# A change to a kernel

A Trainium2 kernel in Tile. Each change is traced through the code before it is run; then its result is given, and at the end why.

## The inputs

From the reference program:

~~~python
D_MODEL = 1024
BATCH = 1
SEQ = 2048
DEPTH = 1
D_MIX = D_MODEL
NORM_EPS = 1e-6
GLA_HEADS = 4
GLA_DK = 64
GLA_DV = 128
GLA_KW = GLA_HEADS * GLA_DK
GLA_VW = GLA_HEADS * GLA_DV
GLA_GATE_RANK = 16
GLA_TAU = 16.0
GLA_CHUNK = 64
RWKV_HEAD = 64
RWKV_W = D_MIX - GLA_VW
RWKV_HEADS = RWKV_W // RWKV_HEAD
RWKV_DECAY_RANK = 64
RWKV_A_RANK = 64
RWKV_GN_EPS = 64e-5
GLA_SPLITS = (GLA_KW, GLA_KW, GLA_VW, GLA_GATE_RANK, GLA_VW)
RWKV_SHIFT_SPLITS = (RWKV_W, RWKV_W, RWKV_W, RWKV_DECAY_RANK, RWKV_A_RANK)
GLA_IN = sum(GLA_SPLITS)
RWKV_SHIFT_W = sum(RWKV_SHIFT_SPLITS)
RWKV_IN = RWKV_SHIFT_W + RWKV_W
IN_WIDTH = GLA_IN + RWKV_IN
GRID_W = 64
CTX_LEN = 256
N_MIXERS = 3
MIX_SHORTCONV = 0
MIX_HYENA = 1
MIX_ATTN = 2
CONV_W = 3
EPS = 1e-6
HY_ORDER = 2
HY_EMB = 33
HY_BANDS = (HY_EMB - 1) // 2
HY_FILTER_HIDDEN = 64
HY_FAST_DECAY = 0.3
HY_SLOW_DECAY = 1.5
HY_TARGET = 1e-2
HEAD_DIM = 128
N_Q_HEADS = D_MODEL // HEAD_DIM
N_KV_HEADS = 2
AXIS_DIM = HEAD_DIM // 2
def setup_inputs(seed=0):
    out = dict(first_inputs(seed))
    for name, value in second_inputs(seed + 1).items():
        if name != "x":
            out[name + "_2"] = value
    return out
def setup_inputs(seed=0):
    import zlib
    import numpy as np
    out = dict(_drawn_inputs(seed))
    spreads = {}
    factors = {'gla_gate_bias': 3.004,
     'rwkv_w_up': 3.572,
     'rwkv_a0': 3.399,
     'rwkv_k_k': 2.676,
     'rwkv_ln_w': 2.889,
     'rwkv_ln_b': 6.505,
     'ada_b_2': 3.568,
     'norm_g_2': 4.091}
    for name, (base, spread) in spreads.items():
        noise = np.random.default_rng([zlib.crc32(name.encode()), seed]).standard_normal(out[name].shape)
        drawn = base * np.exp(spread * noise) if base else spread * noise
        out[name] = jnp.asarray(drawn.astype(out[name].dtype))
    for name, factor in factors.items():
        out[name] = (out[name] * factor).astype(out[name].dtype)
    return out
~~~

## The kernel

This version passes the check below. Parts that the changes do not touch are left out, as marked.

~~~python
import itertools
from contextlib import ExitStack
import concourse.bass as bass
import concourse.tile as tile
from concourse import mybir
from concourse._compat import with_exitstack
F32 = mybir.dt.float32
F32R = mybir.dt.float32r
BF16 = mybir.dt.bfloat16
I32 = mybir.dt.int32
U32 = mybir.dt.uint32
AF = mybir.ActivationFunctionType
OP = mybir.AluOpType
AX = mybir.AxisListType
PSUM = bass.MemoryType.PSUM
DRAM = bass.MemoryType.DRAM
T, D = 2048, 1024
KD = D // 128
NB, TB = 4, 512
NE, CAP = 16, 256
SB, EV, AHEAD = 3, 3, 2
HALF = 21
EPS = 1e-6
fills = itertools.count()
def fill(pool, n):
    name = f"fill{next(fills)}"
    pool.tile([128, n], F32, name=name, tag=name)
def bcast_rows(ap, n):
    return bass.AP(tensor=ap.tensor, offset=ap.offset, ap=[[0, 128], [1, n]])
@with_exitstack
def block_kernel(ctx: ExitStack, tc: tile.TileContext, A: dict, out: bass.AP, dbg=None, upto=99):
    nc = tc.nc
    dbg = dbg or {}
    x = A["x"].rearrange("b t d -> (b t) d")
    out = out.rearrange("b t d -> (b t) d")
    const = ctx.enter_context(tc.tile_pool(name="const", bufs=1))
    dram = ctx.enter_context(tc.tile_pool(name="dram", bufs=1, space=DRAM))
    wp = ctx.enter_context(tc.tile_pool(name="wp", bufs=2))
    ji = const.tile([128, 128], F32)
    nc.gpsimd.iota(ji, pattern=[[1, 128]], base=0, channel_multiplier=-1,
                   allow_small_or_imprecise_dtypes=True)
    ident = const.tile([128, 128], F32)
    nc.vector.tensor_scalar(ident, ji, 0.0, None, op0=OP.is_equal)
    mhalf = const.tile([128, 1], F32)
    nc.vector.memset(mhalf, -0.5)
    def rsqrt(dst, src):
        nc.gpsimd.tensor_tensor(dst, src, mhalf.to_broadcast(list(src.shape)), op=OP.pow)
    def wsplit(src, a, pool=wp, n=512, bufs=3, eng=nc.vector):
        raw = pool.tile([128, a, n // a], F32, name="wraw", tag="wraw", bufs=bufs)
        nc.sync.dma_start(raw, src)
        hi = pool.tile([128, a, n // a], F32R, name="whi", tag="whi", bufs=bufs)
        nc.scalar.activation(hi, raw, AF.Copy)
        lo = pool.tile([128, a, n // a], F32R, name="wlo", tag="wlo", bufs=bufs)
        eng.tensor_tensor(lo, raw, hi, op=OP.subtract)
        return hi, lo
    turns_lo = itertools.cycle((nc.gpsimd, nc.vector))
    def wparts(w, c0, k4):
        return wsplit(w[k4 * 128:k4 * 128 + 512, c0:c0 + 128].rearrange("(k p) c -> p k c", p=128), 4,
                      eng=next(turns_lo))
    def dense(ps, rhs, tick, parts):
        for k4 in range(0, KD, 4):
            hi, lo = parts()
            for k in range(4):
                rh, rl = rhs(k4 + k)
                nc.tensor.matmul(ps, hi[:, k, :], rh, start=(k4 + k == 0), stop=False)
                nc.tensor.matmul(ps, hi[:, k, :], rl, start=False, stop=False)
                nc.tensor.matmul(ps, lo[:, k, :], rh, start=False, stop=(k4 + k == KD - 1))
            tick()
    def row(pool, src, name, **kw):
        t = pool.tile([128, D], F32, name=name, **kw)
        nc.sync.dma_start(t, bcast_rows(src, D))
        return t
    sc = const.tile([128, 8], F32)
    fill(const, 24)
    ones = const.tile([128, 1], F32R)
    nc.scalar.activation(ones, mhalf, AF.Copy, scale=-2.0)
    def modulation(chunks, acc_tile, row_tile, bank):
        for c in chunks:
            acc = acc_tile()
            cols = slice(c * 512, c * 512 + 512)
            for k in range(KD):
                raw = wp.tile([128, 512], F32, name="araw", tag="wraw", bufs=3)
# ... lines 83 to 88 left out
            hi = wp.tile([128, 512], F32R, name="ahi", tag="whi", bufs=3)
            nc.scalar.activation(hi, acc, AF.Copy)
            lo = wp.tile([128, 512], F32R, name="alo", tag="wlo", bufs=3)
# ... lines 92 to 101 left out
    mx = dram.tile([12, 128, T], F32, name="mx")
    wa_d = dram.tile([2, 4, 128, T], F32, name="wa_d")
    gin = dram.tile([8, 128, T], F32, name="gin")
    gcs_d = dram.tile([2, 128, T], F32, name="gcs_d")
    gT = dram.tile([KD, 128, T], F32, name="gT")
    orow = dram.tile([T, D], F32, name="orow")
    mvec = [dram.tile([D], F32, name=f"mvec{i}") for i in range(6)]
    lat_d = dram.tile([T, D], F32, name="lat_d")
    hkeep = {}
    pstk = ctx.enter_context(ExitStack())
    psum = pstk.enter_context(tc.tile_pool(name="psum", bufs=1, space=PSUM))
    def pst(tag, shape, bufs=1):
        return psum.tile(shape, F32, name=tag, tag=tag, bufs=bufs)
    gps = ExitStack()
    with ExitStack() as hps:
        ra = ExitStack()
        cst = ra.enter_context(tc.tile_pool(name="cst", bufs=1))
        rp = ra.enter_context(tc.tile_pool(name="rp", bufs=1))
        hp = hps.enter_context(tc.tile_pool(name="hp", bufs=1, side="right"))
        heads1 = []
        done = [0]
        def norm_rows(src, t0, pool=hp, name="xr"):
            xr = pool.tile([128, D], F32, name=name, bufs=3)
            nc.sync.dma_start(xr, src[t0:t0 + 128])
            sq = hp.tile([128, D], BF16, name="sq", tag="ev", bufs=EV)
            ss = hp.tile([128, 2], F32, name="ss", bufs=2)
            nc.scalar.activation(sq, xr, AF.Square, accum_out=ss[:, 0:1])
            nc.vector.tensor_scalar(ss[:, 0:1], ss[:, 0:1], 1.0 / D, EPS, op0=OP.mult, op1=OP.add)
            rsqrt(ss[:, 1:2], ss[:, 0:1])
            return xr, ss[:, 1:2]
        nw_bc = hp.tile([128, D], F32)
# ... lines 133 to 135 left out
        def over_tokens():
            nw = rp.tile([1, D], F32, name="nw", tag="ar", bufs=3)
            nc.sync.dma_start(nw, A["norm_w"])
            one = rp.tile([1, 128], F32, name="one", tag="Ak", bufs=6)
            nc.vector.memset(one, 1.0)
            for c in range(0, D, 512):
                p = pst("mm", [128, 512], 2)
                nc.tensor.matmul(p, one, nw[:, c:c + 512], start=True, stop=True)
                nc.scalar.activation(nw_bc[:, c:c + 512], p, AF.Copy)
        def fetch(n=3, *where):
            if todo and len(ready) < n:
                xr, rs = norm_rows(x, todo.pop(0), *where)
                if len(todo) >= 4 * (NB - 1):
                    if len(todo) == 4 * NB - 1:
                        over_tokens()
                    nc.vector.scalar_tensor_tensor(xr, xr, rs, nw_bc, op0=OP.mult, op1=OP.mult)
                else:
                    nc.scalar.activation(xr, xr, AF.Copy, scale=rs)
                    nc.gpsimd.tensor_tensor(xr, xr, nw_bc, op=OP.mult)
                ready.append(xr)
# ... lines 156 to 159 left out
        def at(s, rank, step):
            plan.setdefault(s, []).append((rank, step))
        def tick():
            for _, step in sorted(plan.pop(slot[0], ()), key=lambda t: t[0]):
                step()
            slot[0] += 1
            for _ in range(2 if heads1 and done[0] < 4 else 0):
                next(heads1[0])
        def run(stages, s, rank):
            def step():
                d = next(stages, None)
                if d is not None:
                    at(slot[0] + d, rank, step)
                else:
                    chains[0] += rank == 0
            at(s, rank, step)
        hT = [hp.tile([128, KD, TB], F32R, name=f"hT{i}") for i in range(2)]
        for b, p in order:
            if p == "m":
                hkeep[b] = [dram.tile([128, KD, TB], F32, name=f"hk{b}{i}") for i in range(2)]
# ... lines 180 to 197 left out
        for (_, p), (_, after) in zip(order, order[1:] + [(0, "")]):
# ... lines 199 to 207 left out
        def parts():
            while len(wready) < AHEAD:
                piece = next(pieces, None)
                if piece is None:
                    break
                wready.append((piece, wparts(A["w_in"][0], *piece)))
            return wready.pop(0)
# ... lines 215 to 222 left out
        vrow = rp.tile([nv, 128], F32, name="vrow", tag="s", bufs=SB)
# ... lines 224 to 232 left out
        vc = const.tile([128, nv], F32)
        nc.vector.tensor_copy(vc, pv[:, :nv])
        def vcol(nme, i):
            return vc[:, col[nme] + i:col[nme] + i + 1]
        omu = cst.tile([128, 13], F32)
        nc.vector.tensor_scalar(omu, vc[:, :13], -1.0, 1.0, op0=OP.mult, op1=OP.add)
        half = cst.tile([128, 12], F32)
        nc.vector.tensor_scalar(half[:, 0:8], vc[:, 13:21], 0.5, None, op0=OP.mult)
        nc.vector.tensor_scalar(half[:, 8:12], vc[:, 25:29], 0.5, None, op0=OP.mult)
        oka = cst.tile([128, 4], F32)
        nc.vector.tensor_scalar(oka, half[:, 8:12], -1.0, 1.0, op0=OP.mult, op1=OP.add)
        pmod = rp.tile([128, 64], F32, name="pmod", tag="s", bufs=SB)
# ... lines 245 to 247 left out
        amask = cst.tile([128, 128], BF16)
# ... lines 249 to 251 left out
        first = hp.tile([128, 256], BF16)
        nc.vector.memset(first, 1.0)
        nc.vector.memset(first.rearrange("p (c t) -> p c t", t=64)[:, :, 0:1], 0.0)
        def sums(t):
            for o in (0, 256):
                h = t[:, o:o + 256]
                nc.vector.tensor_tensor_scan(h, first, h, 0.0, op0=OP.mult, op1=OP.add)
        hsel = cst.tile([128, 2], F32)
# ... lines 260 to 262 left out
        S = cst.tile([128, 4, 64], F32)
        TX = cst.tile([128, 2, 4, 4, 64], F32)
        LX = cst.tile([128, 1536], F32)
        PR = cst.tile([128, 136], F32)
        WP = cst.tile([128, 2, 4, 64], F32)
        carry = cst.tile([128, 13], F32)
        nc.gpsimd.memset(carry, 0.0)
        Ld = dram.tile([2, 2, 4, 4, 2, 32, 32], F32, name="Ld")
        Xd = dram.tile([2, 2, 2, 4, 4, 2, 32, 32], F32, name="Xd")
# ... lines 272 to 275 left out
        modulate = modulation(range(0, 4), lambda: hp.tile([128, 512], F32, name="acc"), lambda: ev(),
                              lambda: pst("mm", [128, 512], 2))
        def clear():
            nc.vector.memset(S, 0.0)
            nc.gpsimd.memset(TX, 0.0)
        at(6, 0, clear)
        def proj(c0, at=""):
            w = []
            def mine():
                piece, w = parts()
                assert piece[0] == c0
                return w
# ... lines 288 to 313 left out
            return ps
        def pair(c0, after=None):
            ps = [pst(("ss", "pu")[i], [128, TB]) if heads1 else pst("mm", [128, TB], 2) for i in range(2)]
            for k in range(KD):
# ... lines 318 to 334 left out
        raw = rp.tile([128, 512], F32, name="upr", tag="s", bufs=SB)
        nc.scalar.dma_start(raw[0:64], A["rwkv_w_up"][0])
        nc.scalar.dma_start(raw[64:128], A["rwkv_a_up"][0])
        up = [hp.tile([128, 512], F32R, name=f"up{i}") for i in range(2)]
        raw2 = rp.tile([128, 512], F32, name="gur", tag="s", bufs=SB)
# ... lines 340 to 342 left out
        gup = hp.tile([96, 256], F32R, name="gup")
        def prepare():
            nc.scalar.activation(up[0], raw, AF.Copy)
            nc.vector.tensor_sub(up[1], raw, up[0])
            nc.scalar.activation(gup, raw2[0:96, 0:256], AF.Copy)
            nc.vector.tensor_sub(raw2[64:96, 0:256], raw2[64:96, 0:256], gup[64:96])
            nc.scalar.activation(gup[64:96], raw2[64:96, 0:256], AF.Copy)
        at(3, 0, prepare)
        lnw_bc, lnb_bc = (cst.tile([128, 512], F32, name=n) for n in ("lnw", "lnb"))
        def norm_weights():
            nc.sync.dma_start(lnw_bc, bcast_rows(A["rwkv_ln_w"], 512))
            nc.sync.dma_start(lnb_bc, bcast_rows(A["rwkv_ln_b"], 512))
        at(8, 1, norm_weights)
        def ev(n=TB, dt=F32):
            return hp.tile([128, n], dt, name="ev", tag="ev", bufs=EV)
# ... lines 358 to 381 left out
        def decays(b, e):
            nc.scalar.activation(e[0:64], e[0:64], AF.Tanh)
            eh, el = (hp.tile([128, n], F32R, name=f"e{i}")[:, 0:TB] for i, n in enumerate((TB, TB + 120)))
# ... lines 385 to 403 left out
        def others(b, starts, after):
# ... lines 405 to 415 left out
            raw = wp.tile([128, KD, 16], F32, name="gwr", tag="wraw", bufs=3)
            nc.sync.dma_start(raw, A["w_in"][0][:, 1024:1040].rearrange("(k p) c -> p k c", p=128))
            gw = wp.tile([128, KD, 32], F32R, name="gw", tag="whi", bufs=3)
# ... lines 419 to 445 left out
        def gate_sums(b, ps):
            e = hp.tile([96, TB], F32R, name="ev", tag="ev", bufs=EV)
# ... lines 448 to 463 left out
        def start_heads():
            for _ in modulate:
                pass
            ra.close()
            L = dict(shared, gp=gps.enter_context(tc.tile_pool(name="gp", bufs=1, reuse_waits="tile")))
            heads1.append(gla_stages(nc, L))
# ... lines 470 to 491 left out
    op_ = rw.enter_context(tc.tile_pool(name="op", bufs=1, side="right", reuse_waits="tile"))
    wo = []
    for c in range(2):
        for k in range(KD):
            raw = wp.tile([128, 512], F32, name="wraw", tag="wraw", bufs=3)
            nc.sync.dma_start(raw, A["w_out"][0][k * 128:k * 128 + 128, c * 512:c * 512 + 512])
            hi = op_.tile([128, 512], F32R, name=f"wohi{k}{c}")
            nc.scalar.activation(hi, raw, AF.Copy)
            lo = op_.tile([128, 512], F32R, name=f"wolo{k}{c}")
# ... lines 501 to 515 left out
    def bank(tag, shape, bufs):
        return ps2[0].tile(shape, F32, name=tag, tag=tag, bufs=bufs)
# ... lines 518 to 532 left out
    with rw:
        def merged(t0):
            o = op_.tile([128, D], F32, name="o", bufs=2)
            nc.sync.dma_start(o, orow[t0:t0 + 128])
            gt = op_.tile([128, KD, 128], F32, name="gt", bufs=2)
            nc.sync.dma_start(gt, gT[:, :, t0:t0 + 128].rearrange("k p t -> p k t"))
            mT = [op_.tile([128, KD, 128], F32R, name=f"mT{i}", bufs=2) for i in range(2)]
# ... lines 540 to 548 left out
        def heads(n):
            next(gla, None)
            while done[0] < n:
                next(gla)
# ... lines 553 to 555 left out
        for t0 in range(0, T, 128):
            if t0 == T // 2:
# ... lines 558 to 560 left out
                ps2.append(ctx.enter_context(tc.tile_pool(name="ps2", bufs=1, space=PSUM, reuse_waits="tile")))
                h1p = ctx.enter_context(tc.tile_pool(name="h1p", bufs=1, reuse_waits="tile"))
                hlp = hls.enter_context(tc.tile_pool(name="hlp", bufs=1, reuse_waits="tile"))
                hlT[2:4] = [[hlp.tile([128, KD, TB], F32R, name=f"hlT{q}{i}") for i in range(2)]
# ... lines 565 to 574 left out
            x1 = op_.tile([128, D], F32, name="x1", bufs=2)
# ... lines 576 to 593 left out
            if t0 >= T // 2:
                turns = turn_hl(t0 // 128, x1, h1p.tile([128, D], F32, name="hr"), op_, nc.vector)
# ... lines 596 to 599 left out
    yy_d = [dram.tile([KD, 128, TB], F32, name=f"yy_d{q}") for q in range(NB)]
    hl2_d = dram.tile([T, D], F32, name="hl2_d")
    sos = ctx.enter_context(ExitStack())
    sop = sos.enter_context(tc.tile_pool(name="sop", bufs=1, side="right", reuse_waits="tile"))
    with ExitStack() as rc:
        sp = rc.enter_context(tc.tile_pool(name="sp", bufs=1, side="right", reuse_waits="tile"))
        hlT[0:2] = [[(sp if q and i else sop).tile([128, KD, TB], F32R, name=f"hlT{q}{i}") for i in range(2)]
                    for q in range(2)]
        pp = sp.tile([128, T + 32], F32)
# ... lines 609 to 624 left out
        def gates_c(j, qs):
            for q, ps in project(D + 128 * j, qs):
                nc.scalar.activation(pp[:, 1 + q * TB:1 + q * TB + TB], ps, AF.Copy)
        def values(j, qs):
            for q, ps in project(2 * D + 128 * j, qs):
                pq = pp[:, 1 + q * TB:1 + q * TB + TB]
                nc.vector.tensor_mul(pq, ps, pq)
        def conv(j, gates_b):
            for q, ps in gates_b:
                cv = sp.tile([128, TB], F32, name="cv", bufs=3)
                nc.vector.tensor_scalar(cv, pp[:, q * TB:q * TB + TB], cw[:, j:j + 1], None, op0=OP.mult)
                for i in (1, 2):
                    nc.vector.scalar_tensor_tensor(cv, pp[:, q * TB + i:q * TB + i + TB],
                                                   cw[:, 8 * i + j:8 * i + j + 1], cv, op0=OP.mult,
                                                   op1=OP.add)
                nc.vector.tensor_mul(cv, cv, ps)
                nc.sync.dma_start(yy_d[q][j], cv)
                if "yy" in dbg:
                    nc.sync.dma_start(dbg["yy"][j * 128:j * 128 + 128, q * TB:q * TB + TB], cv)
        def conv_parts(yr, yT, t0):
            nc.sync.dma_start(yr, yy_d[t0 // TB][:, :, t0 % TB:t0 % TB + 128].rearrange("k p t -> p k t"))
            nc.scalar.activation(yT[0], yr, AF.Copy)
            nc.vector.tensor_sub(yT[1], yr, yT[0])
        def out_weights(c, k, w):
            raw = wp.tile([128, 512], F32, name="wraw", tag="wraw", bufs=3)
            nc.sync.dma_start(raw, A["sc_w_out_2"][0][k * 128:k * 128 + 128, c * 512:c * 512 + 512])
            nc.vector.tensor_mul(raw, raw, g1[:, c * 512:c * 512 + 512])
            nc.scalar.activation(w[:, 0], raw, AF.Copy)
            nc.vector.tensor_sub(w[:, 1], raw, w[:, 0])
            return w
        def first_tokens(tiles):
            for tt in tiles:
                lr = sop.tile([128, D], F32, name="lr", tag="so", bufs=8)
                nc.sync.dma_start(lr, lat_d[tt * 128:tt * 128 + 128])
                for _ in turn_hl(tt, lr, lr, sp, nc.gpsimd if tt % 2 else nc.vector, tag="cv", bufs=3):
                    pass
# ... lines 661 to 663 left out
        for j in range(KD):
            if j == 0:
# ... lines 666 to 669 left out
                cw_r = sp.tile([24, 128], F32)
# ... lines 671 to 673 left out
                cw = sp.tile([128, 64], F32)
# ... lines 675 to 681 left out
                def so():
                    return sop.tile([128, 512], F32, name="so", tag="so", bufs=8)
                modulate.append(modulation(range(4, 12), so, so, lambda: bank("mm", [128, TB], 6)))
            else:
# ... lines 686 to 689 left out
                else:
                    conv(j, project(128 * j, parts[1]))
                    gb = project(128 * j, parts[0])
                    spare = sop.tile([128, KD, TB], F32R, name="hlT00")
# ... lines 694 to 699 left out
                    for n in ("hlT01", "hlT10"):
                        spare = sop.tile([128, KD, TB], F32R, name=n)
                        wo1 += [out_weights(1, len(wo1) + i, spare[:, 2 * i:2 * i + 2]) for i in range(4)]
            if j == 4:
# ... lines 704 to 710 left out
                router = router_weights(nc, h1p, sop, sop.tile([128, D], F32, name="rsc", tag="so", bufs=8), bank, ident,
                                        A, mvec)
            for k in {5: (0, 1), 6: (2, 3, 4), 7: (5, 6, 7)}.get(j, ()):
                wo.append(out_weights(0, k, sop.tile([128, 2, 512], F32R, name="so", tag="so", bufs=8)))
# ... lines 715 to 717 left out
    ep = ctx.enter_context(tc.tile_pool(name="ep", bufs=1, reuse_waits="tile"))
    with ExitStack() as rd:
        dp = rd.enter_context(tc.tile_pool(name="dp", bufs=1, side="right", reuse_waits="tile"))
        def route(tt, lr, rs):
            h2T = [dp.tile([128, KD, 128], F32R, name=f"h2T{i}", bufs=2 - i) for i in range(2)]
# ... lines 723 to 738 left out
            lp = dp.tile([32, 128], F32, name="lp", bufs=2)
# ... lines 740 to 743 left out
            lg = dp.tile([128, NE], F32, name="lg", bufs=2)
            nc.vector.scalar_tensor_tensor(lg, pl[:, 0:NE], rs(), shrw, op0=OP.mult, op1=OP.add)
            sm = dp.tile([128, 4], F32, name="sm", bufs=2)
            nc.vector.tensor_reduce(sm[:, 0:1], lg, axis=AX.X, op=OP.max)
            nc.vector.tensor_scalar(sm[:, 1:2], sm[:, 0:1], -1.0, None, op0=OP.mult)
            ee = dp.tile([128, NE], F32, name="ee", bufs=2)
# ... lines 750 to 754 left out
            for i, ne in enumerate((4, NE)):
                a8.append(dp.tile([128, NE // ne, ne, 8], F32, name=f"a8{i}", bufs=2))
# ... lines 757 to 760 left out
            for i, rk in enumerate(ranks):
# ... lines 762 to 764 left out
                few = dp.tile([128, 128], BF16, name="few", bufs=2)
                nc.vector.tensor_scalar(few, rk["A"][:, cols], rk["jsh"][:, 0:1].bitcast(F32), 0.0, op0=OP.is_ge,
                                        op1=OP.add, accum_out=rk["first"][:, tt:tt + 1])
            yield
        def product(ps, c, ks):
            for k in ks:
                w = wo[c * KD + k]
                nc.tensor.matmul(ps, yT[0][:, k], w[:, 0], start=(k == 0), stop=False)
                nc.tensor.matmul(ps, yT[0][:, k], w[:, 1], start=False, stop=False)
                nc.tensor.matmul(ps, yT[1][:, k], w[:, 0], start=False, stop=(k == KD - 1))
        def step(*rs):
            for r in rs:
                next(r)
        def scaled(lr, rs, tt, eng):
            h2 = dp.tile([128, D], F32, name="h2", bufs=2)
            if eng is nc.gpsimd:
                nc.scalar.activation(h2, lr, AF.Copy, scale=rs)
                eng.tensor_tensor(h2, h2, G2, op=OP.mult)
            else:
                eng.scalar_tensor_tensor(h2, lr, rs, G2, op0=OP.mult, op1=OP.mult)
            eng.tensor_tensor(h2, h2, sh2, op=OP.add)
            nc.sync.dma_start(hl2_d[tt * 128:tt * 128 + 128], h2)
        idle = iter([0] * 99)
        r1 = r2 = idle
        for tt in range(16):
# ... lines 790 to 792 left out
            else:
                yr = dp.tile([128, KD, 128], F32, name="yr", bufs=2)
                yT = [dp.tile([128, KD, 128], F32R, name=f"yyT{i}", bufs=2) for i in range(2)]
                conv_parts(yr, yT, t0)
            lr = dp.tile([128, D], F32, name="lr", bufs=3)
            nc.sync.dma_start(lr, lat_d[t0:t0 + 128])
            if tt == 0:
                affb = ep.tile([128, 16, NE], F32)
                ranks = [rank_constants(nc, ep, bits, ne) for bits, ne in ((5, 4), (3, NE))]
                cs8 = slot_constants(nc, ep, ji, ident, ranks[1]["grp"])
            ss = dp.tile([128, 4], F32, name="nss", bufs=4)
            rs = ss[:, 3:4]
            now = route(tt, lr, lambda rs=rs: rs)
            for c in range(2):
# ... lines 807 to 813 left out
                junk = dp.tile([128, 512], BF16, name="junk", bufs=2)
# ... lines 815 to 834 left out
    ep = ctx.enter_context(tc.tile_pool(name="ep2", bufs=1, side="right", reuse_waits="tile"))
    experts(nc, tc, locals())
def norm_scale(nc, pool, rsqrt, xr, tag="junk", bufs=1):
    junk = pool.tile([128, D], BF16, name="junk", tag=tag, bufs=bufs)
    ss = pool.tile([128, 2], F32, name="nss", bufs=4)
    nc.scalar.activation(junk, xr, AF.Square, accum_out=ss[:, 0:1])
    nc.vector.tensor_scalar(ss[:, 0:1], ss[:, 0:1], 1.0 / D, EPS, op0=OP.mult, op1=OP.add)
    rsqrt(ss[:, 1:2], ss[:, 0:1])
    return ss[:, 1:2]
def router_weights(nc, pool, rest, scr, bank, ident, A, mvec):
# ... lines 845 to 861 left out
    shrw = rest.tile([128, NE], F32, name="shrw")
    nc.vector.tensor_copy(shrw, pc[:, 0:NE])
    nc.vector.tensor_tensor(rw, rw, cols[:, 0, :, None].to_broadcast([128, KD, NE]), op=OP.mult)
    rwp = pool.tile([128, KD, 2 * NE], F32R, name="rwp")
    nc.scalar.activation(rwp[:, :, 0:NE], rw, AF.Copy)
    nc.vector.tensor_sub(rwp[:, :, NE:2 * NE], rw, rwp[:, :, 0:NE])
    pair = rest.tile([32, NE], F32, name="pair")
    nc.vector.tensor_add(pair, ident[0:32, 0:NE], ident[0:32, NE:2 * NE])
    return rwp, pair, shrw
def rank_constants(nc, ep, bits, ne):
    pid = ep.tile([128, 1], I32, name="pid")
    nc.gpsimd.iota(pid, pattern=[[0, 1]], base=0, channel_multiplier=1)
    ints = ep.tile([128, 4], I32, name="ints")
# ... lines 875 to 878 left out
    fl = ep.tile([128, 3], F32, name="fl")
    nc.vector.tensor_copy(fl, ints[:, 0:3])
    nc.vector.scalar_tensor_tensor(fl[:, 0:1], fl[:, 2:3], 1.0 / ne, fl[:, 0:1], op0=OP.mult, op1=OP.add)
    jsh = ep.tile([128, 30 // bits], I32, name=f"jsh{bits}")
# ... lines 883 to 885 left out
    q8 = ep.tile([128, 16 // ne, ne, 8], F32, name="q8")
    nc.gpsimd.iota(q8, pattern=[[0, 16 // ne], [8, ne], [0, 8]], base=0, channel_multiplier=0,
                   allow_small_or_imprecise_dtypes=True)
    grp = ep.tile([128, 128], F32, name=f"grp{bits}")
    nc.vector.tensor_scalar(grp, q8.rearrange("p a e b -> p (a e b)"), fl[:, 1:2], None, op0=OP.is_equal)
    return dict(A=ep.tile([128, T], F32, name=f"A{bits}"), jsh=jsh, grp=grp, bits=bits,
                first=ep.tile([128, 16], F32, name=f"first{bits}"))
def slot_constants(nc, ep, ji, ident, grp):
    slots = ep.tile([128, CAP], F32, name="slots")
    nc.gpsimd.iota(slots, pattern=[[1, CAP]], base=0, channel_multiplier=0,
                   allow_small_or_imprecise_dtypes=True)
    slotb = ep.tile([128, CAP], BF16, name="slotb")
    nc.vector.tensor_copy(slotb, slots)
    onesr = ep.tile([128, CAP], F32, name="onesr")
    nc.vector.memset(onesr, 1.0)
    bef = ep.tile([128, 128], F32, name="bef")
    nc.vector.scalar_tensor_tensor(bef, ji, 0.0, grp, op0=OP.is_gt, op1=OP.mult)
    aux = ep.tile([128, 16, NE, 5], BF16, name="aux")
    pf = ep.tile([128, 1], F32, name="pf")
# ... lines 905 to 908 left out
    picks = [ep.tile([128, 16, 32], BF16, name=f"picks{i}") for i in range(2)]
    for t in picks:
        nc.vector.memset(t, 0.0)
    four = ep.tile([128, 5], BF16, name="four")
# ... lines 913 to 915 left out
    return dict(slotb=slotb, onesr=onesr, bef=bef, aux=aux, picks=picks, four=four)
def rank_stages(nc, ep, bank, rk, found):
    bits, jsh, A8 = rk["bits"], rk["jsh"], rk["A"]
    K = ep.tile([128, 1], I32, name="K", bufs=2)
    nc.vector.memset(K, 0)
    cand = jsh[:, 0:1]
    junk = ep.tile([128, T], BF16, name="kjunk")
    n = 30 // bits
    for r in range(n):
        cnt = ep.tile([128, 2], F32, name="cnt", bufs=2)
# ... lines 926 to 934 left out
        if r + 1 < n:
            Kj = ep.tile([128, 1], I32, name="Kj", bufs=2)
            nc.vector.tensor_tensor(Kj, K, jsh[:, r + 1:r + 2], op=OP.bitwise_or)
        inc = ep.tile([128, 1], I32, name="inc", bufs=2)
        nc.vector.tensor_scalar(inc, pn[:, 0:1], -1.0, float(1 << (30 - bits - bits * r)), op0=OP.add,
                                op1=OP.mult)
        if r + 1 < n:
            cand = ep.tile([128, 1], I32, name="cand", bufs=2)
            nc.vector.tensor_tensor(cand, Kj, inc, op=OP.bitwise_or)
        K2 = ep.tile([128, 1], I32, name="K", bufs=2)
        nc.vector.tensor_tensor(K2, K, inc, op=OP.bitwise_or)
        K = K2
        yield
    found.append(K.bitcast(F32))
def experts(nc, tc, L):
    ep, bank, ident, affb, out, hl2_d = (L[n] for n in ("ep", "bank", "ident", "affb", "out", "hl2_d"))
    A, wsplit, dram, row, mvec, ranks = (L[n] for n in ("A", "wsplit", "dram", "row", "mvec", "ranks"))
# ... lines 952 to 954 left out
    aT = dram.tile([NE, T], F32, name="aT")
    nc.sync.dma_start(aT, rest["A"][0:128:8])
    As = ep.tile([128, CAP], F32)
    nc.sync.dma_start(As, aT.rearrange("e (j i) -> (e j) i", j=8))
    def places(thr, n):
        gt = ep.tile([128, 2, CAP], F32, name="gt", tag="gt")
        c2 = ep.tile([128, 2], F32, name="c2")
# ... lines 962 to 967 left out
        bs = ep.tile([128, 4], F32, name="bs")
        nc.vector.tensor_copy(bs[0:n], pn[0:n, 0:4])
        nc.vector.tensor_add(bs[0:n, 3:4], bs[0:n, 1:2], bs[0:n, 2:3])
        sc = ep.tile([128, 2, CAP], F32, name="sc", tag="sc")
# ... lines 972 to 975 left out
        pos = ep.tile([128, CAP], F32, name="pos")
# ... lines 977 to 980 left out
        posT = ep.tile([128, 2, n], F32, name=f"posT{n}")
# ... lines 982 to 986 left out
    left = ep.tile([128, 16, NE], F32)
# ... lines 988 to 993 left out
    def others():
        yield from rank_stages(nc, ep, bank, rest, found)
        posT.append(places(found[1], 128))
        yield
    ranking = others()
    g2 = row(ep, mvec[5], "g2")
    def select(e):
# ... lines 1001 to 1004 left out
        for t4 in range(0, 16, 4):
            oh = ep.tile([128, 4, CAP], BF16, name="oh", bufs=4)
# ... lines 1007 to 1012 left out
        sums = ep.tile([128, CAP], BF16, name="sums", bufs=2)
# ... lines 1014 to 1017 left out
        ax = ep.tile([128, 2, 8], F32, name="ax", bufs=2)
        nc.vector.tensor_copy(ax[:, :, 0:5], pi[:, 0:16].rearrange("p (s a) -> p s a", s=2)[:, :, 0:5])
        idx = ep.tile([128, 2], I32, name="idx", bufs=2)
# ... lines 1021 to 1024 left out
        for s in range(2):
            xs.append(ep.tile([128, D], F32, name="xs", bufs=2))
# ... lines 1027 to 1029 left out
    def turn(xs):
        xT = ep.tile([128, KD, 2, CAP], F32R, name="xT", bufs=2)
        for s in range(2):
            for g in range(2):
                p = bank("tr", [128, 4, 128], 2)
                for k in range(4):
                    nc.tensor.transpose(p[:, k, :], xs[s][:, (4 * g + k) * 128:(4 * g + k + 1) * 128], ident)
                hi, lo = (xT[:, 4 * g:4 * g + 4, i, s * 128:s * 128 + 128] for i in range(2))
                nc.scalar.activation(hi, p, AF.Copy)
                end = nc.vector.tensor_sub(lo, p, hi)
        return xT, end
    now = select(0)
    xT, end = turn(now[2])
    for e in range(NE):
# ... lines 1044 to 1047 left out
        hT = [ep.tile([128, KD, CAP], F32R, name=f"hidT{i}", bufs=1) for i in range(2)]
        for f2 in range(4):
            gu = []
            for i, w in enumerate(("moe_w_gate_2", "moe_w_up_2")):
# ... lines 1052 to 1065 left out
                gu.append(ep.tile([128, 2, CAP], F32, name=("gate", "up")[i], tag=("gt", "sc")[i]))
# ... lines 1067 to 1069 left out
            for f in range(2):
                th = ep.tile([128, CAP], F32, name="eth", bufs=2)
# ... lines 1072 to 1078 left out
        ys = [ep.tile([128, D], F32, name="ys", bufs=4) for _ in range(2)]
        for c in range(2):
            cs = slice(c * 512, c * 512 + 512)
            po = [bank("mm", [128, 512], 6) for _ in range(2)]
            for k2 in range(0, KD, 2):
                hi, lo = wsplit(A["moe_w_down_2"][0, e][k2 * 128:k2 * 128 + 256, cs]
                                .rearrange("(k p) c -> p k c", p=128), 2, ep, 1024, 4)
                for s in range(2):
                    ss = slice(s * 128, s * 128 + 128)
                    for i in range(2):
                        k = k2 + i
                        nc.tensor.matmul(po[s], hT[0][:, k, ss], hi[:, i], start=(k == 0), stop=False)
                        nc.tensor.matmul(po[s], hT[0][:, k, ss], lo[:, i], start=False, stop=False)
                        nc.tensor.matmul(po[s], hT[1][:, k, ss], hi[:, i], start=False, stop=(k == KD - 1))
            for s in range(2):
                nc.vector.scalar_tensor_tensor(ys[s][:, cs], po[s], ax[:, s, 6:7], g2[:, cs], op0=OP.mult,
                                               op1=OP.mult)
        added = [nc.gpsimd.indirect_dma_start(out=out, in_=ys[s], in_offset=None, compute_op=OP.add,
                                              out_offset=bass.IndirectOffsetOnAxis(ap=idx[:, s:s + 1], axis=0))
                 for s in range(2)]
        tc.declare_no_dep(added[1].ins, added[0].ins, reason="an expert takes a token once")
def rwkv_tiles(rp):
    def tmp(name, shape=(128, 4, 128), bufs=1):
        return rp.tile(list(shape), F32, name=name, tag=name, bufs=bufs)
    def scr(name, shape=(128, 4, 128), tag="s", bufs=SB):
        return rp.tile(list(shape), F32, name=name, tag=tag, bufs=bufs)
    return tmp, scr
def rwkv_prepare(nc, blk, q, Ap, L):
    rp, pst, ident, vcol = L["rp"], L["pst"], L["ident"], L["vcol"]
    mx, wa_d, half, oka = L["mx"], L["wa_d"], L["half"], L["oka"]
    hsel, amask = (L[n] for n in ("hsel", "amask"))
    Ld, rsqrt, lnb_bc = L["Ld"], L["rsqrt"], L["lnb_bc"]
    T4 = [128, 4, 128]
    tmp, scr = rwkv_tiles(rp)
    def c64(t):
        return t.rearrange("p a (c t) -> p a c t", t=64)
    t0 = blk * 256 + q * 128
    r, k, v = (tmp("rkv"[j], T4, 2 - j // 2) for j in range(3))
    for j, d in ((1, k), (0, r), (2, v)):
        nc.sync.dma_start(d, mx[4 * j:4 * j + 4, :, t0:t0 + 128].rearrange("a p t -> p a t"))
    cs, ta = tmp("cs"), tmp("ta")
    for g, d in enumerate((cs, ta)):
        nc.sync.dma_start(d, wa_d[g, :, :, t0:t0 + 128].rearrange("a p t -> p a t"))
    yield 2
# ... lines 1123 to 1128 left out
    GC = tmp("GC", [128, 4, 2], 4)
# ... lines 1130 to 1133 left out
    km = tmp("km")
# ... lines 1135 to 1162 left out
    ar = tmp("ar", [128, 4, 2, 2, 64], 3)
    nc.vector.tensor_mul(ar[:, :, :, 0, :], c64(kk), Ep8[:, :, :, 0:64])
    nc.vector.tensor_mul(ar[:, :, :, 1, :], c64(r), Ep8[:, :, :, 1:65])
    nc.vector.tensor_scalar(ta, ta, -0.5, -0.5, op0=OP.mult, op1=OP.add)
    nc.vector.tensor_mul(ta, ta, kk)
    nc.vector.tensor_mul(ta, ta, En)
    nc.vector.tensor_mul(km, km, En)
    tok = {}
    for nme, s in (("ks", km), ("bs", ta), ("v", v)):
        yield 2 if nme == "ks" else 1
        pT = pst("rp", T4, 3)
        for p in range(4):
            nc.tensor.transpose(pT[:, p, :], s[:, p, :], ident)
        for c in range(2):
            tok[nme, c] = tmp("t" + nme, [128, 4, 64], 6)
            for h in range(2):
                o = h if nme != "bs" else 1 - h
                nc.scalar.activation(tok[nme, c][o * 64:o * 64 + 64],
                                     pT[c * 64:c * 64 + 64, :, h * 64:h * 64 + 64], AF.Copy)
# ... lines 1182 to 1187 left out
    for c in range(2):
        yield 1
        pA = [pst("rp", T4, 3) for _ in range(2)]
        for p in range(4):
            for i, s in enumerate((km, ta)):
                for h in range(2):
                    hs, o = slice(h * 64, h * 64 + 64), 64 * (h ^ i)
                    nc.tensor.matmul(pA[i][o:o + 64, p, :], s[hs, p, c * 64:c * 64 + 64],
                                     ar[hs, p, c].rearrange("p a t -> p (a t)"),
                                     start=True, stop=True)
        ent = {}
        ent["Ak"] = tmp("Ak", T4, 6)
        nc.vector.tensor_mul(ent["Ak"], pA[0], amask[:, None, :].to_broadcast(T4))
        for a, bufs in ((0, 4), (1, 6)):
            ent["Ab" + str(a)] = tmp("Ab" + str(a), [128, 4, 64], bufs)
            cs_ = slice(64 * a, 64 * a + 64)
            nc.vector.tensor_mul(ent["Ab" + str(a)], pA[1][:, :, cs_],
                                 amask[:, None, cs_].to_broadcast([128, 4, 64]))
        for h in range(2):
            for bl in range(2):
                o = (1 - h) * 64 + bl * 32
                nc.sync.dma_start(Ld[blk % 2, bl, 2 * q + c, :, h].rearrange("p s t -> s p t"),
                                  ent["Ab0"][o:o + 32, :, bl * 32:bl * 32 + 32])
        ent.update(ar=ar, c=c, GC=GC, bo=bo, **{n: tok[n, c] for n in ("ks", "bs", "v")})
        Ap.append(ent)
def rwkv_chain(nc, blk, Ap, L):
    rp, pst = L["rp"], L["pst"]
    S, TX, Ld, Xd = (L[n] for n in ("S", "TX", "Ld", "Xd"))
    orow, rsqrt, dbg, lnw_bc = (L[n] for n in ("orow", "rsqrt", "dbg", "lnw_bc"))
    T4 = [128, 4, 128]
    tmp, scr = rwkv_tiles(rp)
    TT = TX[:, blk % 2]
    Lx = L["LX"][:, 0:1024].rearrange("u (i m) -> u i m", m=32)
    X = L["LX"][:, 1024:1536].rearrange("u (i m) -> u i m", m=16)
# ... lines 1222 to 1237 left out
    for o in (0, 1):
        us = slice(64 * o, 64 * o + 64)
        nc.sync.dma_start(Xc.rearrange("b c p h (m o) i -> (b c p h) m o i", o=2)[:, :, o], Lx[us, 0:16])
        nc.sync.dma_start(Xr[:, 512 * o:512 * o + 512], X[64 * o:64 * o + 32].rearrange("u i m -> u (i m)"))
    Xr = Xr.rearrange("(c p h) (o i m) -> h o i (c p) m", p=4, h=2, o=2, m=16)
    TM = tmp("TM", [128, 4, 4, 32])
    def TM1(o):
        return TM[o:o + 32].rearrange("i c p m -> i (c p m)").rearrange("i (o u m) -> i o u m", o=2, m=16)
    for bl in range(2):
        for h in range(2):
            o = h * 64 + bl * 32
            nc.sync.dma_start(TT[o:o + 32, :, :, bl * 32:bl * 32 + 32].rearrange("m c p i -> m (c p) i"),
                              Xc[bl, :, :, h].rearrange("c p m i -> m (c p) i"))
        for h in range(2):
            o = (1 - h) * 64 + bl * 32
            if bl:
                nc.sync.dma_start(TM[o:o + 32], Xc[bl, :, :, h].rearrange("c p m i -> m c p i"))
            else:
                for w in range(2):
                    nc.sync.dma_start(TM1(o)[:, w], Xr[h, w])
    yield 3
    pP = pst("pu", [128, 4, 4, 32])
    for c in range(4):
        for p in range(4):
            for h in range(2):
                o = (1 - h) * 64
                nc.tensor.matmul(pP[o + 32:o + 64, c, p, :], Ap[c]["Ab0"][o:o + 32, p, 32:64],
                                 TM1(o)[:, :, 4 * c + p, :].rearrange("i o m -> i m o"), start=True, stop=True)
    P = scr("P", [128, 4, 4, 32], "c", 1)
    for h in range(2):
        o = h * 64 + 32
        nc.scalar.activation(P[o:o + 32], pP[o:o + 32], AF.Copy)
    yield 1
    pQ = pst("pu", [128, 16, 32])
    for c in range(4):
        for p in range(4):
            for h in range(2):
                o = (1 - h) * 64 + 32
                nc.tensor.matmul(pQ[h * 64:h * 64 + 32, c * 4 + p, :], P[o:o + 32, c, p, :], TM[o:o + 32, c, p, :],
                                 start=True, stop=True)
    for h in range(2):
        nc.vector.tensor_copy(TT[h * 64:h * 64 + 32].rearrange("m c p t -> m (c p) t")[:, :, 32:64],
                              pQ[h * 64:h * 64 + 32])
    halves = [slice(0, 64), slice(64, 128)]
    V4 = [128, 4, 64]
    for c in range(4):
        yield 1
        e = Ap[c]
        ar = e["ar"][:, :, e["c"]]
        px, py = pst("pu", V4), pst("wy", V4)
        for i in range(2):
            for p in range(4):
                for t, o in enumerate((px, py)):
                    for h, hs in enumerate(halves):
                        w = (e["Ak"][hs, p, t * 64:t * 64 + 64], ar[hs, p, t])[i]
                        nc.tensor.matmul(o[halves[h ^ t], p, :], w, (e["v"], S)[i][hs, p, :],
                                         start=(i == 0 and p == 0), stop=(i == 1 and t == 0),
                                         skip_group_check=True)
        W = L["WP"][:, c % 2]
        nc.scalar.activation(W, px, AF.Copy)
        yield 1
        pu, pS = pst("pu", V4), pst("ss", V4)
        for p in range(4):
            for h, hs in enumerate(halves):
                nc.tensor.matmul(pS[hs, p, :], e["ks"][hs, p, :], e["v"][hs, p, :], start=(p == 0), stop=False,
                                 skip_group_check=True)
            for h, hs in enumerate(halves):
                nc.tensor.matmul(pu[halves[1 - h], p, :], TT[hs, c, p, :], W[hs, p, :], start=True, stop=True)
        U = tmp("U", V4, 2)
        nc.vector.tensor_copy(U, pu)
        yield 1
        for p in range(4):
            for h in range(2):
                us = halves[1 - h]
                nc.tensor.matmul(pS[halves[h], p, :], e["bs"][us, p, :], U[us, p, :], start=False,
                                 stop=True, skip_group_check=True)
            for us in halves[::-1]:
                nc.tensor.matmul(py[us, p, :], e["Ab1"][us, p, :], U[us, p, :], start=False,
                                 stop=True, skip_group_check=True)
        nc.vector.tensor_add(S, pS, S)
        nc.vector.tensor_mul(S, S, e["GC"][:, :, e["c"]:e["c"] + 1].to_broadcast(V4))
        if c % 2 == 0:
            Y = tmp("Y", [128, 512], 1)
        Yc = Y[halves[c % 2]].rearrange("t (p h v) -> t p h v", p=4, h=2)
        for h in range(2):
            nc.scalar.activation(Yc[:, :, h], py[halves[1 - h]], AF.Copy)
        if c % 2 == 1:
            t0 = blk * 256 + (c // 2) * 128
            if "y" in dbg:
                nc.sync.dma_start(dbg["y"][t0:t0 + 128], Y)
            y8 = Y.rearrange("p (h v) -> p h v", v=64)
            st = tmp("st", [128, 4, 8], 2)
# ... lines 1330 to 1336 left out
            nc.vector.tensor_scalar(st[:, 1], st[:, 1], 1.0 / 64, 64e-5, op0=OP.mult, op1=OP.add)
            rsqrt(st[:, 2], st[:, 1])
            nc.vector.tensor_tensor(y8, y8, st[:, 2, :, None].to_broadcast([128, 8, 64]), op=OP.mult)
            nc.vector.tensor_mul(Y, Y, lnw_bc)
            nc.vector.tensor_add(Y, Y, e["bo"])
            nc.sync.dma_start(orow[t0:t0 + 128, 512:1024], Y)
def gla_stages(nc, L):
    gp, A, ji = L["gp"], L["A"], L["ji"]
    gmask = gp.tile([128, 128], U32)
    nc.vector.tensor_scalar(gmask, ji, 0.0, None, op0=OP.is_ge)
    nc.vector.memset(gmask[0:64, 64:128], 0)
    gnw_bc = gp.tile([128, 128], F32)
    nc.sync.dma_start(gnw_bc, bcast_rows(A["gla_norm_w"], 128))
    Sg = [[gp.tile([128, 128], F32, name=f"Sg{i}{g}") for g in range(2)] for i in range(2)]
    gsc = [gp.tile([128, 2, 2, 128], F32, name=f"gsc{i}") for i in range(2)]
    for t in Sg[0] + gsc:
        nc.gpsimd.memset(t, 0.0)
    L = dict(L, gmask=gmask, gnw_bc=gnw_bc, Sg=Sg, gsc=gsc)
# ... lines 1355 to 1364 left out
def gla_gates(nc, b, gates, L):
    qin, kin, kst, dec = gates
    gp, gin, gcs_d = L["gp"], L["gin"], L["gcs_d"]
    def tmp(name, shape=(128, TB), bufs=1):
        return gp.tile(list(shape), F32, name=name, tag=name, bufs=bufs)
    def scr(name, shape=(128, TB)):
        return gp.tile(list(shape), F32, name=name, tag="gs", bufs=4)
# ... lines 1372 to 1402 left out
def gla_block(nc, b, gates, L):
    gp, pst, ident = L["gp"], L["pst"], L["ident"]
    gin, gmask, Sg, gsc, gnw_bc = (L[n] for n in ("gin", "gmask", "Sg", "gsc", "gnw_bc"))
    orow, rsqrt, dbg = L["orow"], L["rsqrt"], L["dbg"]
    qin, kin, kst, dec = gates
    def tmp(name, shape=(128, TB), bufs=1):
        return gp.tile(list(shape), F32, name=name, tag=name, bufs=bufs)
    for tt in range(4):
# ... lines 1411 to 1417 left out
        V = tmp("gV", (128, 4, 128), 2)
# ... lines 1419 to 1454 left out
        O = tmp("gO", (128, 4, 128), 2)
# ... lines 1456 to 1460 left out
        for h in range(4):
            junk = gp.tile([128, 128], BF16, name="gjunk", bufs=2)
# ... lines 1463 to 1471 left out
_INS = ['x', 'norm_w', 'w_in', 'gla_gate_up', 'gla_gate_bias', 'gla_norm_w', 'rwkv_mu', 'rwkv_w0',
# ... lines 1473 to 1475 left out
_OUTS = [((1, 2048, 1024), 'float32')]
def kernel(**inputs):
# ... lines 1478 to 1483 left out
    arrays, args = {}, {}
    for name in _INS:
        a = _np.ascontiguousarray(inputs[name])
        arrays[f"in_{name}_dram"] = a
        args[name] = nc.dram_tensor(f"in_{name}_dram", a.shape, _mybir.dt.from_np(a.dtype),
                                    kind="ExternalInput").ap()
    outs = []
    for i, (shape, dtype) in enumerate(_OUTS):
        dt = _mybir.dt.from_np(_np.dtype(dtype))
        outs.append(nc.dram_tensor(f"out_{i}_dram", shape, dt, kind="ExternalOutput").ap())
# ... lines 1494 to 1499 left out
~~~

## The check

Each version is built for the chip and then run in the instruction-level simulator with its race detector on. The run must end, and the outputs must be finite and agree with the reference within bounds. A version can fail by a data race, a semaphore race, a deadlock, NaN or inf, wrong values, a read of memory that it has not written, or a refusal by the build. The simulator fills memory that was never written with NaN and refuses most reads of bytes that still belong to an earlier tile. Tile gives a tile its slot at its first write; tiles of one tag take their slots in the order in which the code first writes them, while other ready work may be reordered; a deadlock over slots is found when the kernel is built. The race detector takes semaphore waits and drains, with what follows from them, as order. Queue order serves between TensorE's matmuls and transposes, except in the row-tile case below; on another engine it does not order a compute instruction's write after an earlier compute instruction's read, whatever the distance. It also counts as data races, when nothing orders them, two engines on one PSUM bank and 32-partition quadrant, reads included; two matmuls from different row tiles of one tiling mode into one bank and quadrant; and two Pool instructions in which different Q7 cores both read or both write the same 16 partitions, the cores being counted from each operand's start partition. A wait on an engine's compute instruction covers its earlier compute instructions. Most reads of SBUF or PSUM bytes last written under another tensor's name are refused, padding included.

## Change 1, to the kernel above

~~~diff
--- before.py
+++ after.py
@@ -1097,6 +1097,12 @@
                                               out_offset=bass.IndirectOffsetOnAxis(ap=idx[:, s:s + 1], axis=0))
                  for s in range(2)]
         tc.declare_no_dep(added[1].ins, added[0].ins, reason="an expert takes a token once")
+def burst(nc, tc, products):
+    with ExitStack() as after:
+        for n, (args, kw) in enumerate(products):
+            m = nc.tensor.matmul(*args, **kw, skip_group_check=True)
+            if n == 0:
+                after.enter_context(tc.issue_after(m.ins))
 def rwkv_tiles(rp):
     def tmp(name, shape=(128, 4, 128), bufs=1):
         return rp.tile(list(shape), F32, name=name, tag=name, bufs=bufs)
@@ -1188,13 +1194,14 @@
     for c in range(2):
         yield 1
         pA = [pst("rp", T4, 3) for _ in range(2)]
+        products = []
         for p in range(4):
-            for i, s in enumerate((km, ta)):
+            for i, s in ((1, ta), (0, km)):
                 for h in range(2):
                     hs, o = slice(h * 64, h * 64 + 64), 64 * (h ^ i)
-                    nc.tensor.matmul(pA[i][o:o + 64, p, :], s[hs, p, c * 64:c * 64 + 64],
-                                     ar[hs, p, c].rearrange("p a t -> p (a t)"),
-                                     start=True, stop=True)
+                    products.append(((pA[i][o:o + 64, p, :], s[hs, p, c * 64:c * 64 + 64],
+                                      ar[hs, p, c].rearrange("p a t -> p (a t)")), dict(start=True, stop=True)))
+        burst(nc, L["tc"], products)
         ent = {}
         ent["Ak"] = tmp("Ak", T4, 6)
         nc.vector.tensor_mul(ent["Ak"], pA[0], amask[:, None, :].to_broadcast(T4))
@@ -1213,7 +1220,7 @@
 def rwkv_chain(nc, blk, Ap, L):
     rp, pst = L["rp"], L["pst"]
     S, TX, Ld, Xd = (L[n] for n in ("S", "TX", "Ld", "Xd"))
-    orow, rsqrt, dbg, lnw_bc = (L[n] for n in ("orow", "rsqrt", "dbg", "lnw_bc"))
+    orow, rsqrt, dbg, lnw_bc, tc = (L[n] for n in ("orow", "rsqrt", "dbg", "lnw_bc", "tc"))
     T4 = [128, 4, 128]
     tmp, scr = rwkv_tiles(rp)
     TT = TX[:, blk % 2]
@@ -1257,24 +1264,28 @@
                     nc.sync.dma_start(TM1(o)[:, w], Xr[h, w])
     yield 3
     pP = pst("pu", [128, 4, 4, 32])
-    for c in range(4):
+    products = []
+    for c in reversed(range(4)):
         for p in range(4):
-            for h in range(2):
-                o = (1 - h) * 64
-                nc.tensor.matmul(pP[o + 32:o + 64, c, p, :], Ap[c]["Ab0"][o:o + 32, p, 32:64],
-                                 TM1(o)[:, :, 4 * c + p, :].rearrange("i o m -> i m o"), start=True, stop=True)
+            for o in (0, 64):
+                products.append(((pP[o + 32:o + 64, c, p, :], Ap[c]["Ab0"][o:o + 32, p, 32:64],
+                                  TM1(o)[:, :, 4 * c + p, :].rearrange("i o m -> i m o")),
+                                 dict(start=True, stop=True)))
+    burst(nc, tc, products)
     P = scr("P", [128, 4, 4, 32], "c", 1)
     for h in range(2):
         o = h * 64 + 32
         nc.scalar.activation(P[o:o + 32], pP[o:o + 32], AF.Copy)
     yield 1
     pQ = pst("pu", [128, 16, 32])
+    products = []
     for c in range(4):
         for p in range(4):
             for h in range(2):
                 o = (1 - h) * 64 + 32
-                nc.tensor.matmul(pQ[h * 64:h * 64 + 32, c * 4 + p, :], P[o:o + 32, c, p, :], TM[o:o + 32, c, p, :],
-                                 start=True, stop=True)
+                products.append(((pQ[h * 64:h * 64 + 32, c * 4 + p, :], P[o:o + 32, c, p, :], TM[o:o + 32, c, p, :]),
+                                 dict(start=True, stop=True)))
+    burst(nc, tc, products)
     for h in range(2):
         nc.vector.tensor_copy(TT[h * 64:h * 64 + 32].rearrange("m c p t -> m (c p) t")[:, :, 32:64],
                               pQ[h * 64:h * 64 + 32])
@@ -1285,35 +1296,37 @@
         e = Ap[c]
         ar = e["ar"][:, :, e["c"]]
         px, py = pst("pu", V4), pst("wy", V4)
+        products = []
         for i in range(2):
             for p in range(4):
                 for t, o in enumerate((px, py)):
                     for h, hs in enumerate(halves):
-                        w = (e["Ak"][hs, p, t * 64:t * 64 + 64], ar[hs, p, t])[i]
-                        nc.tensor.matmul(o[halves[h ^ t], p, :], w, (e["v"], S)[i][hs, p, :],
-                                         start=(i == 0 and p == 0), stop=(i == 1 and t == 0),
-                                         skip_group_check=True)
+                        w = (ar[hs, p, t], e["Ak"][hs, p, t * 64:t * 64 + 64])[i]
+                        products.append(((o[halves[h ^ t], p, :], w, (S, e["v"])[i][hs, p, :]),
+                                         dict(start=(i == 0 and p == 0), stop=(i == 1 and t == 0))))
+        burst(nc, tc, products)
         W = L["WP"][:, c % 2]
         nc.scalar.activation(W, px, AF.Copy)
         yield 1
         pu, pS = pst("pu", V4), pst("ss", V4)
+        products = []
         for p in range(4):
             for h, hs in enumerate(halves):
-                nc.tensor.matmul(pS[hs, p, :], e["ks"][hs, p, :], e["v"][hs, p, :], start=(p == 0), stop=False,
-                                 skip_group_check=True)
+                products.append(((pu[halves[1 - h], p, :], TT[hs, c, p, :], W[hs, p, :]), dict(start=True, stop=True)))
             for h, hs in enumerate(halves):
-                nc.tensor.matmul(pu[halves[1 - h], p, :], TT[hs, c, p, :], W[hs, p, :], start=True, stop=True)
+                products.append(((pS[hs, p, :], e["ks"][hs, p, :], e["v"][hs, p, :]), dict(start=(p == 0), stop=False)))
+        burst(nc, tc, products)
         U = tmp("U", V4, 2)
         nc.vector.tensor_copy(U, pu)
         yield 1
+        products = []
         for p in range(4):
-            for h in range(2):
-                us = halves[1 - h]
-                nc.tensor.matmul(pS[halves[h], p, :], e["bs"][us, p, :], U[us, p, :], start=False,
-                                 stop=True, skip_group_check=True)
-            for us in halves[::-1]:
-                nc.tensor.matmul(py[us, p, :], e["Ab1"][us, p, :], U[us, p, :], start=False,
-                                 stop=True, skip_group_check=True)
+            for o, w in ((pS, e["bs"]), (py, e["Ab1"])):
+                for h, hs in enumerate(halves):
+                    us = halves[1 - h]
+                    products.append(((o[hs if o is pS else us, p, :], w[us, p, :], U[us, p, :]),
+                                     dict(start=False, stop=True)))
+        burst(nc, tc, products)
         nc.vector.tensor_add(S, pS, S)
         nc.vector.tensor_mul(S, S, e["GC"][:, :, e["c"]:e["c"] + 1].to_broadcast(V4))
         if c % 2 == 0:
~~~

### Trace

1. Hunks.
- New `burst`: issues a list of matmuls with `skip_group_check=True`; after the first, `tc.issue_after(m.ins)` adds a NoSync edge from each later one to the first. TensorE only.
- `rwkv_prepare`: order becomes `((1, ta), (0, km))`; touches `pA[0]`, `pA[1]` (tag `rp`, 3 bufs); reads `L["tc"]`.
- `rwkv_chain` head: reads `L["tc"]`.
- `pP` (tag `pu`): `c` reversed, `o` in (0, 64) instead of (64, 0).
- `pQ` (tag `pu`): same order, through `burst`.
- `px`, `py` (tags `pu`, `wy`): terms swapped, `ar`·`S` at `i == 0`, `Ak`·`v` at `i == 1`.
- `pu`, `pS` (tags `pu`, `ss`): `pu` products now precede `pS` products for each `p`.
- Last group: `py` order changes from `halves[::-1]` to `halves[1 - h]`.

2. The key `tc`. The dictionary handed to the two rwkv functions is built in lines left out; the verdict does not rest on it. The printed `experts(nc, tc, locals())` and `dict(shared, gp=...)` do not settle it.

3. Slot order of tag `rp`. Tile gives a slot at the first write. Now `pA[1]` is written first, then `pA[0]`. Per call of `rwkv_prepare` the printed tiles of the tag are three `pT`, then two pairs `pA`. At `c = 0` the pair needs two of three slots; each `pT` is released by its ScalarE copies, which are written earlier in the code. At `c = 1`, `pA[1]` takes the third slot, `pA[0]` waits for a release by `tensor_mul(ent["Ak"], pA[0], ...)` or the `Ab` products of `c = 0`, which depend only on earlier matmuls and slots of `Ak`, `Ab0`, `Ab1`. Two live tiles of three: no new cycle.

4. Values of `pA`. Each tile is 4 × 128 × 4 = 2048 bytes, one bank. For `i = 1`: `h = 0` reads rows 0:64 and writes partitions 64:128; `h = 1` reads rows 64:128 and writes 0:64. For `i = 0` rows and partitions match. Each bank and quadrant pair is written from one row tile only. All products have `start=True, stop=True`, nothing accumulates, and cleared bits leave the data. Order is irrelevant to the values.

5. `pP`, 4 × 4 × 32 × 4 = 2048 bytes. `o = 0`: rows 0:32 write partitions 32:64; `o = 64`: rows 64:96 write 96:128. First trip `c = 3, p = 0` reads `TM1(o)[:, :, 12, :]`, a middle trip `c = 2, p = 1` index 9, the last `c = 0, p = 3` index 3. All 16 indices are covered for both `o`, which is what the copies `P[o:o + 32]` at 32 and 96 read. One row tile per quadrant.

6. `pQ`: `h = 0` reads rows 96:128 and writes partitions 0:32; `h = 1` reads 32:64 and writes 64:96. Operands and order are as before, single products, disjoint quadrants.

7. `px`, `py` accumulation. Each is 4 × 64 × 4 = 1024 bytes, padded to its own bank. The Trainium skill, "PSUM — Partial Sum Buffer", states that a first matmul clears the written-bits of the whole bank on the quadrants it writes, so interleaved groups must have one such matmul, issued first. At `i = 0, p = 0` four starts occur: `px[0:64]`, `px[64:128]`, `py[64:128]`, `py[0:64]`, one per bank and half. For `p = 1..3` the bits are clear and the product overwrites; at `i = 1` the bits are set and it adds. The sum `ar`·`S` + `Ak`·`v` is the same. Pairing: `w` index 0 is `ar[hs, p, t]` with `S`, index 1 is `Ak` with `e["v"]`; both tuples were swapped together. Shapes stay [64, 64].

8. Can the scheduler move a non-start product ahead of its start? In the new order the starts read `S`, which is late, while the `i = 1` products read `Ak` and `v`, ready early. `px[0:64, 0]` at `i = 1` overlaps the start's bytes, so it follows by write-after-write. At `p = 2`, `i = 1` follows `i = 0, p = 2` likewise, and that product reads `S` and `ar`, the same tiles as the starts. All sixteen `i = 0` products follow the first product by the `issue_after` edge and have no later input than the four starts; `py`'s tile-level slot wait applies to every write into `py`. With equal readiness the priority heap takes the starts first. `nc.vector.memset(S, 0.0)` in `clear` writes `S` before the chain, and both orders read it in this group.

9. `pu`, `pS`. Previously the `pS` starts came first and needed only `ks`, `v`. Now the first product is `pu[64:128, 0]`, which waits on `W` (ScalarE copy of `px`) and on the single slot of tag `pu`, released by that same copy. All `pS` products hang behind it. The `pS` starts at `p = 0` write halves 0:64 and 64:128; `p = 1..3` read the same tiles and come later in the code. Does the delay close a cycle? The slot of `ss` is freed by `tensor_add(S, pS, S)` of the previous `c`, which `px` already needed through `S`. No cycle within the chain.

10. Row tiles in the last group. `pS[hs]` is written in step 9 from rows `hs` and here from rows `us = halves[1 - h]`: same bank and quadrants, different row tile. This needs semaphore order. Chain: the product reads `U`, `nc.vector.tensor_copy(U, pu)` waits on all eight `pu` products, and a wait on a TensorE compute instruction covers earlier ones. Issue order for `p = 3` is now `pu, pu, pS, pS`. The last `pu` product precedes `pS[0:64, 3]` and `pS[64:128, 3]`. In the passing order it was `pS, pS, pu, pu`, and the wait covered every `pS` product.

11. Following it. The first product of the last group is `pS[0:64, 0]` from rows 64:128, waiting on `U`. `pS[0:64, 3]` from rows 0:64 comes after the last `pu` product, so the wait through `U` misses it. Both are 64 × 64 tiles, same bank, quadrants 0 and 1, columns 0:64 against 192:256. The same skill page says row tiles may not share a bank at once, whatever the columns. Tile gives two TensorE instructions queue order only, and the `issue_after` edge is NoSync. Could `pS` at `p = 3` be issued earlier? It follows the first `pu` product by the edge, at which time `W` is complete and every `pu` product is ready, if `TT` is, which the first product reads too. Program priority then keeps the written order. No printed line closes the pair.

12. `py` in the last group. `py[us]` is written from rows `us`, while step 7 wrote `py[halves[h ^ 1]]` from rows `hs`: also different row tiles. The last product of step 7 (`i = 1, p = 3, t = 1`) follows the last `px` product, so the wait for `W` misses it, yet the wait of `U` on later `pu` products covers it. `halves[1 - h]` for `h = 0, 1` equals `halves[::-1]`. The next `c`'s starts into `py` wait on the slot release by the `Yc` copies.

13. Weighing. Values, slots and operands hold in steps 3 to 9 and 12. Step 11 leaves two matmuls from different row tiles on the bank of `pS`, quadrants 0 and 1 (and likewise 2 and 3), without a semaphore between them, met at `c = 0` of the first chain. The origin of `L["tc"]` stays unseen. The forecast is a data race, a PSUM bank conflict on `pS`.

Verdict before the run: it fails with a data race (chance of passing: 10 in 100).

### Result

The version failed with a data race.

~~~text
PsumBankConflict: PSUM bank conflict (core 0): PE WRITE(ss_2727) and the earlier PE WRITE(ss_2727) both use PSUM bank 7, partitions 0-31, and nothing orders them: the earlier instruction is PE instruction #1256 and engine PE is only synchronized with PE instructions through #1255. PSUM collision: two Tensor Engine matmuls from different row tiles (stationary operands at SBUF partitions 0 and 64, tiling mode 64x64) write the same PSUM bank quadrant (partitions 0-63 and 0-63) without ordering. The PE array runs different row tiles of one tiling mode concurrently; on trn2 this is NRT error 1004 (PSUM_COLLISION) at 4 or more fp32 columns per matmul and silently wrong sums at 1-2 columns.
Prior Instruction I-2742 :  PE Matmult out=[dt.float32@ss_2727_set+192:[[256, 64], [1, 64]]] in=[dt.float32@tv_1478_set+192:[[256, 64], [1, 64]], dt.float32@tks_1403_set+192:[[256, 64], [1, 64]]] start_tensor_calc=False stop_tensor_calc=False tile_size=(64, 64) tile_position=(0, 0) 
Current Instruction I-2781 :  PE Matmult wait:S[DVE_49]>=290 out=[dt.float32@ss_2727_set:[[256, 64], [1, 64]]] in=[dt.float32@U_2744_set+16384:[[256, 64], [1, 64]], dt.float32@tbs_1442_set+16384:[[256, 64], [1, 64]]] start_tensor_calc=False stop_tensor_calc=True tile_size=(64, 64) tile_position=(64, 0) 
~~~

## Trying a fix

Step 11 found it: #1256, I-2742, is `pS[0:64, 3]` (offset 192, row tile 0); I-2781 is `pS[0:64, 0]` from row 64. The wait through `U` ends at #1255, the last `pu` product. A `pu` product must close the list.

~~~diff
--- before.py
+++ after.py
@@ -1316,4 +1316,5 @@
             for h, hs in enumerate(halves):
                 products.append(((pS[hs, p, :], e["ks"][hs, p, :], e["v"][hs, p, :]), dict(start=(p == 0), stop=False)))
+        products.append(products.pop(-3))
         burst(nc, tc, products)
         U = tmp("U", V4, 2)
~~~

For `p = 3` the list ends `pu, pS, pS, pu`, so the copy into `U` waits on a product behind all eight `pS` products, and the last group inherits that order. The burst still opens with `pu`; values and slots stay. The remaining risk is the scheduler moving the last `pu` product ahead of a `pS` product, since no edge joins them, or a later fault that the first one hid. Equal readiness makes the former unlikely. Chance of passing: 85 in 100.

The patched version passed the check.

The pass confirms that the product that was #1256, and `pS[64:128, 3]` with it, now sit inside the wait through `U`; no edge forces that order, and the patched version was not run on a chip. "A `pu` product must close the list" is too strong: any semaphore order behind the last `pS` products would do. The patch cures the fault. It gives up one `pu` product's place before the last two `pS` products; the burst still opens with `pu`.

## Why change 1 failed

The rule, from the message and the Trainium skill's "PSUM — Partial Sum Buffer": matmuls from different row tiles of one tiling mode must not write one bank and quadrant without synchronization, whatever the columns.

Before the change, each trip over `p` put its `pS` products ahead of its `pu` products, so the copy into `U` waited behind every `pS` product. Whether the two matmuls meet in time on trn2 was not tried.

The trace in hindsight. The forecast before the first run was right. Steps 10 and 11 decided it, and the run bears out the issue order that they assumed.

Step 1, "`py` order changes": the order is `halves[1]`, `halves[0]` in both versions, as step 12 corrects. Step 8, "All sixteen `i = 0` products follow the first product": fifteen follow, the sixteenth being the first. Step 7, "must have one such matmul", is too strict: a region set to zero beforehand, with no such matmul, would serve too.

Step 2 rested on left-out lines; the build shows that `L["tc"]` exists. Step 3 counted printed `rp` tiles only. Steps 8 and 11 guessed at scheduler priority. Step 13's quadrants 2 and 3 and its `c = 0` are likely; the message names neither. The trace named no second fault, and the patched version showed none.

To carry over. When matmuls are reordered and two groups write one PSUM bank and quadrant from different row tiles of one tiling mode, check that something besides queue order, such as a wait through another engine, puts every write of the first group before the second. A wait on a TensorE compute instruction covers that instruction and the compute instructions issued before it, not those issued after it.
